# A change to a kernel

A Trainium2 kernel in Tile. Each change is traced through the code before it is run; then its result is given, and at the end why.

## The inputs

From the reference program:

~~~python
D_MODEL = 1024
BATCH = 1
SEQ = 2048
DEPTH = 2
DEC_BATCH = 1
DEC_SEQ = 64
PAST_LEN = 256
CHUNK = 64
HEAD_DIM = 64
N_HEADS_A = 16
N_KV_A = 2
WINDOW_A = 128
PAST_CHUNKS_A = WINDOW_A // CHUNK
N_HEADS_B = 16
PAST_CHUNKS_B = 8
REL_CLIP_B = 128
T5_BUCKETS = 32
T5_MAX_DIST = 128
WIDTH_A = N_HEADS_A * HEAD_DIM
WIDTH_B = N_HEADS_B * HEAD_DIM
IN_A = 2 * WIDTH_A + 2 * N_KV_A * HEAD_DIM
IN_B = 2 * WIDTH_B + 2 * N_HEADS_B * HEAD_DIM
EPS = 1e-6
NEG_INF = -1e30
kernel_name = 'hybrid_streaming_swa_sink_chunkband_step'
_drawn_inputs = setup_inputs
def setup_inputs(seed: int = 0) -> dict:
    key = jax.random.key(seed)
    ks = jax.random.split(key, 20)
    f32 = jnp.float32
    la = min(WINDOW_A, PAST_LEN)
    lb = min(PAST_CHUNKS_B * CHUNK, PAST_LEN)
    nrm = lambda k, shape, s=1.0: (jax.random.normal(k, shape, f32) * s).astype(f32)
    return {
        'x_prompt': nrm(ks[0], (BATCH, SEQ, D_MODEL)),
        'x_sample': nrm(ks[1], (DEC_BATCH, DEC_SEQ, D_MODEL)),
        'cache_k_a': nrm(ks[2], (DEC_BATCH, la, N_KV_A, HEAD_DIM)),
        'cache_v_a': nrm(ks[3], (DEC_BATCH, la, N_KV_A, HEAD_DIM)),
        'cache_k_b': nrm(ks[4], (DEC_BATCH, lb, N_HEADS_B, HEAD_DIM)),
        'cache_v_b': nrm(ks[5], (DEC_BATCH, lb, N_HEADS_B, HEAD_DIM)),
        't5_table': nrm(ks[6], (T5_BUCKETS, N_HEADS_A), 0.3),
        'norm_a': 1.0 + nrm(ks[7], (D_MODEL,), 0.02),
        'w_in_a': nrm(ks[8], (D_MODEL, IN_A), D_MODEL ** -0.5),
        'q_norm_a': 1.0 + nrm(ks[9], (HEAD_DIM,), 0.02),
        'k_norm_a': 1.0 + nrm(ks[10], (HEAD_DIM,), 0.02),
        'sinks_a': nrm(ks[11], (N_HEADS_A,), 0.5),
        'w_out_a': nrm(ks[12], (WIDTH_A, D_MODEL), WIDTH_A ** -0.5),
        'norm_b': 1.0 + nrm(ks[13], (D_MODEL,), 0.02),
        'w_in_b': nrm(ks[14], (D_MODEL, IN_B), D_MODEL ** -0.5),
        'q_norm_b': 1.0 + nrm(ks[15], (HEAD_DIM,), 0.02),
        'k_norm_b': 1.0 + nrm(ks[16], (HEAD_DIM,), 0.02),
        'rel_bias_b': nrm(ks[17], (N_HEADS_B, 2 * REL_CLIP_B + 1), 0.3),
        'w_out_b': nrm(ks[18], (WIDTH_B, D_MODEL), WIDTH_B ** -0.5),
    }
def setup_inputs(seed=0):
    import zlib
    import numpy as np
    out = dict(_drawn_inputs(seed))
    spreads = {}
    factors = {'t5_table': 2.804,
     'norm_a': 2.834,
     'q_norm_a': 8.0,
     'sinks_a': 64.0,
     'norm_b': 2.726,
     'q_norm_b': 8.0,
     'rel_bias_b': 4.377}
    for name, (base, spread) in spreads.items():
        noise = np.random.default_rng([zlib.crc32(name.encode()), seed]).standard_normal(out[name].shape)
        drawn = base * np.exp(spread * noise) if base else spread * noise
        out[name] = __import__('jax').numpy.asarray(drawn.astype(out[name].dtype))
    for name, factor in factors.items():
        out[name] = (out[name] * factor).astype(out[name].dtype)
    return out
~~~

## The kernel

This version passes the check below. Parts that the changes do not touch are left out, as marked.

~~~python
import math
from contextlib import ExitStack
import concourse.bass as bass
import concourse.tile as tile
from concourse import mybir
from concourse.masks import make_identity
from concourse._compat import with_exitstack
F32 = mybir.dt.float32
F32R = mybir.dt.float32r
F16 = mybir.dt.float16
I32 = mybir.dt.int32
AF = mybir.ActivationFunctionType
ALU = mybir.AluOpType
AX = mybir.AxisListType
P = 128
D = 1024
KC = 8
SEQ = 2048
TS = 64
TOK = SEQ + TS
UT = 256
NU = SEQ // UT
NT = SEQ // P
NO = 8
OT = TOK // NO
HD = 64
CA = 128
CB = 256
# ... lines 29 to 31 left out
WB = 3
XB = 4
XN = 7
EARLY = 3
MORE = 4.7
WN = 12
AVG_A = 5.02
AL, AP_ = 0.7, 4
BL, BP_ = 1.8, 4
FR = 0.6
KEEP = [1, 1] + [0] * (NU - 1)
PACE_B = 2.45
PACE_S = 2.9
# ... lines 45 to 50 stand in the diff
    tc: tile.TileContext,
    x0: bass.AP,
    x0_rows: bass.AP,
    w_kv_a: bass.AP,
    w_qg_a: bass.AP,
    w_o_a: bass.AP,
    w_in_b: bass.AP,
    w_o_b: bass.AP,
    norms: bass.AP,
    qk_gain: bass.AP,
    k_gain_row: bass.AP,
    sinks: bass.AP,
    t5_table: bass.AP,
    t5_onehot: bass.AP,
    rel_rev: bass.AP,
# ... lines 66 to 80 left out
):
    nc = tc.nc
    cp = ctx.enter_context(tc.tile_pool(name="cp", bufs=1))
    sb = ctx.enter_context(tc.tile_pool(name="sb", bufs=2))
    pp = ctx.enter_context(tc.tile_pool(name="pp", bufs=2, space=bass.MemoryType.PSUM))
    dr = ctx.enter_context(tc.tile_pool(name="dr", bufs=1, space=bass.MemoryType.DRAM))
    uid = [0]
    def const(shape, name, dt=F32):
        return cp.tile(shape, dt, tag=name, name=name)
    def t(tag, shape, bufs=2, dt=F32):
        uid[0] += 1
        return sb.tile(shape, dt, tag=tag, name=f"{tag}_{uid[0]}", bufs=bufs)
    def psum(tag, cols, bufs, pool=None):
        uid[0] += 1
        return (pool or pp).tile([P, cols], F32, tag=tag, name=f"{tag}_{uid[0]}", bufs=bufs)
    scores_pool = [None]
    psum_a = psum_b = lambda tag, cols, bufs: psum(tag, cols, bufs, scores_pool[0])
    load = nc.sync.dma_start
    store = nc.sync.dma_start
# ... lines 100 to 116 left out
    held = {}
# ... lines 118 to 132 left out
    S_W, C_B, G_B = (lambda h, i=i: scl[:, h, i : i + 1] for i in range(3))
# ... lines 134 to 142 left out
    def scan(i=None):
        if pending:
            j, raw = pending.pop()
# ... lines 146 to 149 left out
        if i is not None:
            raw = t("scan", [P, 512], 2)
            dst = raw if i < 80 else raw.rearrange("p (e c) -> p e c", e=2)
            behind(load(dst, scan_source(i)).ins, held["last"])
            pending.append((i, raw))
    def times(dst, a, c):
        nc.vector.tensor_scalar(dst, a, c, 1.0, op0=ALU.mult, op1=ALU.mult)
# ... lines 157 to 175 left out
    def everywhere(h, o):
        ps = psum("tp", 512, 1)
        nc.tensor.matmul(ps[:, 0:3], ones[0:1, 0:1].to_broadcast([1, P]), o, start=True, stop=True)
        nc.vector.tensor_copy(scl[:, h], ps[:, 0:3])
    def input_top(h):
        mv = most[:, 8 * h : 8 * h + 8]
        nc.vector.tensor_tensor(mv, mv, gain[:, 1, :], op=ALU.mult)
        largest(h, 8 * h, 8 * h + 8)
    def input_across(h):
        across(h, h + 1)
        e, r, o = row[:, 16:17], row[:, 17:18], row[:, 20:23]
# ... lines 187 to 193 stand in the diff
    def output_top():
        largest(8, 64, 80)
        largest(9, 80, 84)
    def output_across():
        across(8, 10)
        nc.vector.tensor_reduce(row[:, 10:11], row[:, 0:8], axis=AX.X, op=ALU.max)
        nc.vector.scalar_tensor_tensor(
            row[:, 9:10], row[:, 10:11], float(D), row[:, 9:10], op0=ALU.mult, op1=ALU.max
# ... lines 202 to 204 left out
        times(o[:, 0:1], r[:, 0:1], WB_)
        nc.vector.scalar_tensor_tensor(
            o[:, 1:2], r[:, 1:2], 8.0, r[:, 2:3], op0=ALU.mult, op1=ALU.mult
# ... lines 208 to 214 left out
    def scale_work(hp, u, e):
        at = 2 * u + e
# ... lines 217 to 278 left out
        load(near, bass.AP(tensor=src.tensor, offset=src.offset, ap=[[VL - 1, P], [1, 256]]))
# ... lines 280 to 293 left out
        load(b, bass.AP(tensor=src.tensor, offset=src.offset, ap=[[VL - 1, P], [P * VL, 4], [1, 256]]))
# ... lines 295 to 297 left out
    def copy_caches(i):
        dst, src, n = (
# ... lines 300 to 306 left out
    og = [dr.tile([P, KC, TOK], F32, tag=n, name=n) for n in ("oga", "ogb")]
# ... lines 308 to 313 left out
    class Background:
        def __init__(self):
            self.queue, self.anchors, self.cost, self.lazy = [], {}, 0.0, False
        def put(self, cost, fn, urgent=False, lazy=False, weights=False):
# ... lines 318 to 327 left out
        def anchor(self, *instructions):
            for r in instructions:
                self.anchors[r.ins.engine] = r.ins
# ... lines 331 to 347 left out
        def drain(self, budget, most=KC):
# ... lines 349 to 356 left out
        def share(self, least, parts, few):
            left = sum(it.weights for it in self.queue)
            self.drain(max(least, self.cost / parts), 1 if left <= few else 2)
    bg = Background()
    def load_weights(g, *specs, scale=None):
        dt = F32R if scale is None else F16
        chunks, raws = [], []
        for src, C in specs:
            J = 512 // C
            for c in range(KC // J):
                chunks.append((src[c // 2, :, J * (c % 2) : J * (c % 2 + 1), :], C, J, J * c))
        spare = 3 if len(specs) > 1 else 0
        def fetch():
# ... lines 370 to 376 stand in the diff
                rv = raw.rearrange("p (k c) -> p k c", k=J)
                held["w"] = load(rv, src).ins
                raws.append(rv)
        def split(i, w):
# ... lines 381 to 388 stand in the diff
                elif g is None:
                    nc.scalar.copy(wh, rv)
                    nc.vector.tensor_tensor(wl, rv, wh.bitcast(F32), op=ALU.subtract)
                else:
                    for j in range(J):
                        s = (gain[:, 0], scale)[g][:, k0 + j : k0 + j + 1]
                        r = nc.scalar.activation(wh[:, j, :], rv[:, j, :], AF.Identity, scale=s)
                        if C == 256:
                            held["wh"] = r.ins
                        nc.vector.scalar_tensor_tensor(
                            wl[:, j, :], rv[:, j, :], s, wide(wh[:, j, :]),
                            op0=ALU.mult, op1=ALU.subtract,
                        )
                fetch()
            return fn
        ws, todo = [], []
        for i, (_, C, J, k0) in enumerate(chunks):
# ... lines 406 to 418 left out
    def weights_of(w, k):
        wt, j = w[k]
        bg.run(wt.item)
        return wt.h[:, j, :], wt.l[:, j, :]
    def parts_of(xx, T, joint):
        if joint:
            return xx[:, : 4 * T].rearrange("p (k s) -> p k s", k=2), None
        v = xx[:, : 4 * T].rearrange("p (e k s) -> p e k s", e=2, k=2)
        return v[:, 0], v[:, 1]
    def load_act(
        src, o, T, squares=False, joint=False, lead=None, cache=None, cached=False, dt=F32R,
        rows=None, scale=None,
    ):
        x = Item()
        x.parts, x.items, x.squares, x.sum = [], [], [], []
# ... lines 434 to 439 stand in the diff
                held["last"] = load(wide(xx[:, : 4 * T]), kept(c)).ins
                x.parts.append(parts_of(xx, T, joint))
            return x
        def fetch():
            c = len(raws)
            if c < 4:
                raw = t("xraw", [P, 2 * OT], XB)
                rv = raw[:, : 2 * T].rearrange("p (k s) -> p k s", k=2)
                held["last"] = load(rv, src[:, 2 * c : 2 * c + 2, o : o + T]).ins
                raws.append(rv)
        def split(c):
            def fn():
# ... lines 452 to 458 stand in the diff
                    cast = nc.scalar.activation(hi, rv, AF.Identity, scale=scale)
                    nc.vector.scalar_tensor_tensor(lo, rv, scale, hi, op0=ALU.mult, op1=ALU.subtract)
                else:
                    if rows is not None:
                        (nc.vector, nc.gpsimd)[c % 2].tensor_tensor(
                            rv, rv, rows[:, :T].unsqueeze(1).to_broadcast([P, 2, T]), op=ALU.mult
                        )
                    cast = nc.scalar.copy(hi, rv)
                    nc.gpsimd.tensor_tensor(lo, rv, wide(hi), op=ALU.subtract)
                if not squares and "first" in held:
                    behind(cast.ins, held["square"])
                    if c:
                        behind(cast.ins, held["first"])
# ... lines 472 to 479 stand in the diff
        def square(c):
            def fn():
                s2 = t("res", [P, 2 * OT], 2)[:, : 2 * T].rearrange("p (k s) -> p k s", k=2)
                sq = nc.scalar.activation(s2, raws[c], AF.Square)
                if lead is not None and c > 0:
                    behind(sq.ins, held["wh"])
                held["square"] = sq.ins
                part = t("o1" if x.sum else "G", [P, 256])
                nc.vector.tensor_tensor(part[:, :T], s2[:, 0], s2[:, 1], op=ALU.add)
                if x.sum:
                    nc.vector.tensor_tensor(x.sum[0][:, :T], x.sum[0][:, :T], part[:, :T], op=ALU.add)
                else:
                    x.sum.append(part)
                fetch()
            return fn
        for _ in range(XB):
# ... lines 496 to 504 left out
    def token_scales(unit, x, ps):
# ... lines 506 to 509 left out
        _, T, tiles = unit
# ... lines 511 to 525 left out
    def token_rows(unit):
        _, T, tiles = unit
        ps = psum("tp", 512, 1)
        for i, (tt, _, _) in enumerate(tiles):
# ... lines 530 to 533 left out
        rows = t("rows", [P, UT], 1)
        nc.vector.tensor_scalar(rows[:, :T], ps[:, :T], HB, 1.0, op0=ALU.mult, op1=ALU.mult)
        return rows
    def row_scales(unit):
        _, T, tiles = unit
        w = len(tiles)
        tt = tiles[0][0]
        acc = t("ms", [P, 8])
        for i, (_, t0, n) in enumerate(tiles):
            r0 = (tt + i) * P
            for h in range(2):
                raw = t("xraw", [P, 2 * OT], XB)
# ... lines 546 to 556 left out
    def project(tile_, xc, w, C, res, ps=None):
        tt, t0, n = tile_
        ps = ps or psum("pj", 512, 2)
        for k in range(KC):
            wh, wl = weights_of(w, k)
# ... lines 562 to 576 left out
    def evacuate(layer, tt, n, ps, C, G, b=None):
# ... lines 578 to 588 left out
        for dst, src in pieces:
# ... lines 590 to 612 left out
    def evacuate_sample(hp, ps, g):
        a = t("pa", [P, 384], 4)
        lo, hi = halves
# ... lines 616 to 620 left out
        low = t("res", [P, 2 * OT], 2)[lo, 0:512]
        nc.scalar.activation(low, ps[hi], AF.Identity, scale=sc[hi])
# ... lines 623 to 630 left out
    def head_norm(n, src, spread=True):
# ... lines 632 to 652 left out
        def scale():
            fv = f[0][:n, :H]
            sv = src.rearrange("p (h d) -> p h d", d=HD)
            nc.vector.tensor_tensor(sv, sv, fv.unsqueeze(2).to_broadcast([n, H, HD]), op=ALU.mult)
        return [bg.put(0.15 * H, squares, True), bg.put(0.1 * H, scale, True)]
    def gate(n, g):
        def fn():
            W = g.shape[1]
            e = t("sq", [P, 256], 2)
            nc.scalar.activation(e[:n, :W], g, AF.Tanh, scale=0.5)
            nc.vector.scalar_tensor_tensor(g, e[:n, :W], 1.0, g, op0=ALU.add, op1=ALU.mult)
        return [bg.put(0.3, fn)]
    def split_v(n, src, vt):
        sv = src.rearrange("p (h d) -> p h d", d=HD)
        nc.scalar.copy(vt[:n, :, 0:HD], sv)
        nc.gpsimd.tensor_tensor(vt[:n, :, HD:P], sv, vt[:n, :, 0:HD].bitcast(F32), op=ALU.subtract)
    def store_kv(layer, rows, kn, v, kdst, vdst):
# ... lines 670 to 677 stand in the diff
    VT = t("values", [P, NT, 2, P], 1, F32R)
    KSA = const([P, CB + TS], "KSA", F32R)
    KSB = const([P, CB + TS], "KSB", F32R)
    VS = const([P, 3, 2, P], "VS", F32R)
    def split_to(dst_hi, dst_lo, src, scale=None):
        if scale is None:
            a = nc.scalar.copy(dst_hi, src)
            b = nc.vector.tensor_tensor(dst_lo, src, wide(dst_hi), op=ALU.subtract)
        else:
            a = nc.scalar.activation(dst_hi, src, AF.Identity, scale=scale)
            b = nc.vector.scalar_tensor_tensor(
# ... lines 689 to 694 stand in the diff
        load(raw[:, :C], ktsrc)
        if both:
            split_to(KSA[0:64, 0:C], KSA[64:128, 0:C], raw[0:64, :C])
            split_to(KSB[64:128, 0:C], KSB[0:64, 0:C], raw[64:128, :C])
        else:
            load(r2[0:64, :C], ktsrc[64:128, :])
            split_to(KSA[0:64, 0:C], KSA[64:128, 0:C], raw[0:64, :C])
            split_to(KSB[0:64, 0:C], KSB[64:128, 0:C], r2[0:64, :C])
        rvv = rv[:, : C].rearrange("p (c h d) -> p c h d", h=2, d=HD)
        load(rvv, vsrc)
        nt = C // P
        for c in range(nt):
            split_to(VS[:, c, :, 0:HD], VS[:, c, :, HD:P], rvv[:, c])
    def transpose(out, in_):
        n = in_.shape[0]
        nc.tensor.transpose(out, in_, ident[:n, :n])
# ... lines 711 to 713 left out
    turn = [0]
# ... lines 715 to 723 left out
    class Filler:
# ... lines 725 to 727 left out
        def add(self, prefetch, weights, gen, early=True):
# ... lines 729 to 731 left out
        def step(self):
            if self.gen is None:
# ... lines 734 to 741 left out
                if self.n + 1 < len(self.jobs):
                    nxt = self.jobs[self.n + 1]
# ... lines 744 to 746 left out
                if self.n + EARLY < len(self.jobs):
                    nxt = self.jobs[self.n + EARLY]
# ... lines 749 to 756 left out
            if not self.attending:
                bg.drain(FR * c)
# ... lines 759 to 763 left out
    finished = {}
    def layer_a():
# ... lines 766 to 768 left out
        def add_unit(qd, place, unit):
            u, T, tiles = unit
# ... lines 771 to 776 left out
            def prefetch():
# ... lines 778 to 780 left out
                cache = None if qd < KEEP[u] else xs[0]
# ... lines 782 to 796 left out
            def take_kv(it, ps):
                tt, t0, n = it.tile
                last = u == NU
# ... lines 800 to 807 left out
            def take_qg(it, ps):
                tt, t0, n = it.tile
# ... lines 810 to 812 left out
            def both(gens):
# ... lines 814 to 885 left out
        def keys(it):
            for q in it.knorm:
                bg.run(q)
            tt, t0, n = it.tile
            tp = psum_a("sa", 512, 4)[:, :n]
# ... lines 891 to 903 left out
        def turned(it, done):
            tp = psum("tp", 512, 1)
# ... lines 906 to 944 left out
        def scores(it):
# ... lines 946 to 949 left out
            tt, t0, n = it.tile
# ... lines 951 to 956 left out
            K = (KA, KB)[kv]
            if u == NU:
                K = (KSA, KSB)[kv]
                k0, nk, b0 = 0, CA + TS, 0
                it.vts = [(VS[:, 0, kv], P), (VS[:TS, 1, kv], TS)]
            elif tt == 0:
                k0, nk, b0 = 0, P, P
                it.vts = [(VT[:, 0, kv], P)]
            else:
                k0, nk, b0 = (tt - 1) * P, 2 * P, 0
# ... lines 967 to 969 left out
            for h in range(4):
                if h % 2 == 0:
                    S = psum_a("sa", 512, 4)
# ... lines 973 to 978 left out
            for j in range(2):
                p = t("p", [P, 640], 3)
                pv = p.rearrange("p (h k) -> p h k", h=2)
# ... lines 982 to 1003 left out
        def values(it):
            qd = it.qd
            tt, t0, n = it.tile
            ph = t("ph", [P, 5, 256], 2, F32R)
            pl = t("pl", [P, 5, 256], 2, F32R)
            hi, lo = [], []
            for c, (vt, kn) in enumerate(it.vts):
                PT = psum_a("sa", 512, 4)
                for h in range(4):
                    transpose(PT[:kn, h * n : (h + 1) * n], it.pe[h // 2][:n, h % 2, c * P : c * P + kn])
                hi.append(ph[:kn, 2 * c : 2 * c + 2, :].rearrange("p a b -> p (a b)")[:, : 4 * n])
                lo.append(pl[:kn, 2 * c : 2 * c + 2, :].rearrange("p a b -> p (a b)")[:, : 4 * n])
                bg.anchor(*split_to(hi[c], lo[c], PT[:kn, : 4 * n]))
            it.hi, it.lo = hi, lo
        def outputs(it):
            qd = it.qd
            tt, t0, n = it.tile
            hi, lo = it.hi, it.lo
            O = psum("o", 512, 1)
# ... lines 1023 to 1058 left out
                    outputs(items[i - 1])
                filler.to(end)
                assert i + 3 >= N or items[i + 3].ready
        return pipeline
    def gate_t(GT, n, scale=0.5):
        J = GT.shape[1]
        gt = t("gt", [P, 256], 1)
# ... lines 1066 to 1072 stand in the diff
        for hh, rows in enumerate(halves):
            nc.scalar.copy(o1v[rows], Ov[64:128, :, hh, :])
# ... lines 1075 to 1081 stand in the diff
        st.w, st.x, st.bias, st.emit = {}, {}, {}, {}
        def add_unit(hp, unit):
            u, T, tiles = unit
            it = Item()
            it.hp, it.unit, it.ready = hp, unit, False
            its.append(it)
            last = u == NU
            cols = slice(2 * hp * HD, (2 * hp + 2) * HD)
            def prefetch():
                for j in range(NO):
                    assert finished["x1", j] == 2 or j * OT >= u * UT + T
                rows = None if hp else token_rows(unit)
                st.x[hp, u] = x = load_act(
                    x1, u * UT, T, False, T == TS, None, xs[1], hp > 0, F16, rows
                )
                return x
            def weights(*m):
                if hp not in st.emit:
                    (st.w[hp],), _, st.emit[hp] = load_weights(1, (w_in_b[hp], 512), scale=gsb[:, hp])
                st.emit[hp](*m)
            def gen():
                xc = st.x.pop((hp, u))
# ... lines 1104 to 1110 stand in the diff
                    if last:
                        pr, sums = evacuate_sample(hp, out[0], it.gate[:, e])
                        it.prs.append(pr)
                        v, kn = pr[:n, 256:384], pr[n:, 0:128]
                        it.todo += [sums] + head_norm(P, pr[:, 0:128]) + gate(P, it.gate[:, e, 0:HD])
                        it.todo.append(
                            store_kv(1, slice(n, P), kn, v, kb_s[192:256, cols], vb_s[192:256, cols])
# ... lines 1118 to 1121 left out
                    pr = evacuate_b(hp, tt, out[0], it.gate[:, e])
                    it.prs.append(pr)
# ... lines 1124 to 1138 left out
        for hp in range(8):
            for unit in order:
                add_unit(hp, unit)
        def queries(it):
            for q in it.todo:
                bg.run(q)
            u, T, tiles = it.unit
# ... lines 1146 to 1148 left out
            tp = psum("tp", 512, 1)
            if u == NU:
                transpose(tp[:, 0:P], it.prs[0][:, 0:P])
                kd = [a[:, CB : CB + TS] for a in (KSA, KSB)]
                q1, q2 = ([QS[:, 2 * e + hh, hh * T : hh * T + T] for hh in range(2)] for e in range(2))
            else:
                for pr, (tt, t0, n) in zip(it.prs, tiles):
                    for j in range(2):
                        transpose(tp[:, j * T + t0 : j * T + t0 + n], pr[:n, j * P : (j + 1) * P])
                it.q1 = t("q1", [P, 2, UT], 2, F32R)
                it.q2 = low_queries().rearrange("p (h s) -> p h s", h=2)
                kd = [a[:, u * UT : (u + 1) * UT] for a in (KA, KB)]
                q1, q2 = ([q[:, hh] for hh in range(2)] for q in (it.q1, it.q2))
            qt = [tp[r, 0:T] for r in halves]
            kt = [tp[r, T : 2 * T] for r in halves]
# ... lines 1164 to 1172 stand in the diff
                        q2[hh][rows], qt[hh], qsc[rows, 1:2], q1[hh][rows].bitcast(F32),
                        op0=ALU.mult, op1=ALU.subtract,
                    )
                    nc.vector.scalar_tensor_tensor(
                        kd[hh][halves[1 - hh]], kt[hh], gk[rows], kd[hh][rows].bitcast(F32),
                        op0=ALU.mult, op1=ALU.subtract,
                    )
                    if it in its[-2:]:
                        nc.scalar.activation(
                            q1[hh][halves[1 - hh]], qt[hh], AF.Identity, scale=qsc[rows, 1:2]
                        )
                return fn
            it.todo = [bg.put(1.0, low(hh, rows), True) for hh, rows in enumerate(halves)]
        def scores(it, i, h):
            u, T, tiles = it.unit
            hp = it.hp
            if hp not in st.bias:
                st.bias[hp] = [bias_tile(1, 2 * hp + e) for e in range(2)]
            tt, t0, n = tiles[i]
            if i == 0 and h == 0:
                for q in it.todo:
                    bg.run(q)
# ... lines 1195 to 1201 stand in the diff
                n, nk, o, w = P, CB + TS, 0, 1
                nc.gpsimd.memset(p[:, nk : 3 * P], 0.0)
                for e in range(4):
                    nc.tensor.matmul(
                        S[:, :nk], QS[:, 2 * (e % 2) + e // 2], (KSA, KSB)[e // 2], start=e == 0, stop=e == 3
                    )
                soft = [(r, st.bias[hp][e][r, b0 : b0 + nk], 0) for e, (r, b0) in enumerate(zip(halves, (256, 320)))]
            else:
                kt0 = max(tt - 4, 0)
                K, k0, nk, w = (KA, KB)[h], kt0 * P, (tt - kt0 + 1) * P, 4
                near, b0 = max(nk - 256, 0), 640 - nk
                o = 512 - near
                for c0, c1 in ((0, near), (near, nk)):
                    if c0 == c1:
                        continue
                    kk = K[:, k0 + c0 : k0 + c1]
                    dst = S[:n, o + c0 : o + c1]
                    nc.tensor.matmul(dst, it.q1[:, h, t0 : t0 + n], kk, start=True, stop=False)
                    nc.tensor.matmul(dst, it.q2[:, h, t0 : t0 + n], kk, start=False, stop=True)
                soft = [(slice(0, n), st.bias[hp][h][:, b0 : b0 + nk], 2 * i + h)]
            for r, b, c in soft:
                mi = nc.vector.tensor_tensor_reduce(
# ... lines 1224 to 1234 stand in the diff
                if u == NU:
                    nc.gpsimd.tensor_tensor(
                        G[:, 0:HD], it.gate[:, 0, 0:HD], it.sm[:, 0:1].to_broadcast([P, HD]), op=ALU.mult
                    )
                    return
                for e in range(len(tiles)):
                    nc.gpsimd.tensor_tensor(
                        G[:n, e * P : (e + 1) * P].rearrange("p (h d) -> p h d", d=HD),
                        it.gate[:n, e].rearrange("p (h d) -> p h d", d=HD),
# ... lines 1244 to 1279 stand in the diff
                vs = VS[:, c].rearrange("p h d -> p (h d)")
                nc.tensor.matmul(O[:, 0:256], it.ph[0][:, c, 0:P], vs, start=c == 0, stop=False)
                nc.tensor.matmul(O[:, 0:256], it.pl[0][:, c, 0:P], vs, start=False, stop=c == 2)
            it.o = o = t("o1", [P, 256])[:, 0:HD]
            for hh, r in enumerate(halves):
                nc.scalar.copy(o[r], O[r, hh * P : hh * P + HD])
            for hh, r in enumerate(halves):
                nc.vector.tensor_tensor(o[r], O[r, hh * P + HD : (hh + 1) * P], o[r], op=ALU.add)
            nc.gpsimd.tensor_tensor(o, it.G[:, 0:HD], o, op=ALU.mult)
        def sample_turned(it):
            tp = psum("o", 512, 1)
            transpose(tp[0:HD, 0:P], it.o)
            o = t("o1", [P, 256])[:, 0:TS]
            for hh, r in enumerate(halves):
                nc.scalar.activation(o[r], tp[0:HD, hh * TS : (hh + 1) * TS], AF.Identity, scale=0.5)
            store(og[1][:, it.hp, SEQ:TOK], o)
            finished[1, NU] = finished.get((1, NU), 0) + 1
# ... lines 1297 to 1339 stand in the diff
            for q in Q2:
                zero(q[0:64, 256:512])
            filler.to(its[1].mark - 5.12)
# ... lines 1343 to 1349 stand in the diff
                c0 = filler.done
                end, near = c0 + (2 * PACE_S if sample else 4 * PACE_B), 1e9
                if x + 2 < len(its):
                    near = its[x + 2].mark
                    if its[x + 1].unit[0] == NU or its[x + 2].unit[0] == NU:
                        near += MORE
                    end = max(its[x + 2].mark, min(end, its[x + 3].mark - 1.0 if x + 3 < len(its) else end))
                def goal(s):
                    filler.to(c0 + min((end - c0) * s / (2 * len(heads)), (near - c0) * s / NS))
                for y, (i, h) in enumerate(heads):
# ... lines 1360 to 1373 stand in the diff
                    goal(2 * y + 2)
                    if not sample and y == QY and x + 1 < len(its):
# ... lines 1376 to 1389 stand in the diff
        if "sums" not in held:
            held["sums"] = t("row", [P, VL], 2)
        assert b <= 6 * P or "scored" in held
        if b <= cut:
            c = (a + 4 * P) % cut
            return BT[:, c : c + b - a]
        return held["sums"][:, a - cut : b - cut]
    def sum_squares(first, o, rv):
        s2 = t("p", [P, 640], 3)[:, : 2 * OT].rearrange("p (k s) -> p k s", k=2)
        nc.scalar.activation(s2, rv, AF.Square)
        ends = sorted({o, o + OT} | {x for x in (cut - 4 * P, cut) if o < x < o + OT})
        for a, b in zip(ends, ends[1:]):
            dst, x = sums(a, b), s2[:, :, a - o : b - o]
            nc.vector.tensor_tensor(dst, x[:, 0] if first else dst, x[:, 1], op=ALU.add)
            if not first:
                nc.vector.tensor_tensor(dst, dst, x[:, 0], op=ALU.add)
    def block_scales(o):
        tiles = [tt for tt in range(NT) if o < (tt + 1) * P <= o + OT]
# ... lines 1408 to 1411 left out
    def output_jobs(layer, half, xin, xout):
# ... lines 1413 to 1424 left out
        def add_unit(j):
# ... lines 1426 to 1434 left out
            def gen():
                oc = st.x.pop(j)
                w = st.w
                for m in range(4):
# ... lines 1439 to 1442 left out
                    for k in range(KC):
                        oh, ol = (a[:, k % 2, :] for a in oc.parts[k // 2])
                        wh, wl = (a[:, m * P : (m + 1) * P] for a in weights_of(w, k))
# ... lines 1446 to 1476 left out
    with tc.manual_schedule(engines={mybir.EngineType.PE}):
# ... lines 1478 to 1483 left out
        with tc.tile_pool(name="pa", bufs=4, space=bass.MemoryType.PSUM) as scores_pool[0]:
            attend_a()
        with tc.tile_pool(name="pb", bufs=2, space=bass.MemoryType.PSUM) as scores_pool[0]:
# ... lines 1487 to 1510 left out
def kernel(**inputs):
# ... lines 1512 to 1523 left out
    ins = {}
# ... lines 1525 to 1575 left out
    for name, arr in ins.items():
        arr = np.ascontiguousarray(arr)
        arrays[f"in_{name}_dram"] = arr
        args.append(
            nc.dram_tensor(f"in_{name}_dram", arr.shape, _mybir.dt.from_np(arr.dtype), kind="ExternalInput").ap()
        )
    for i, shape in enumerate(_OUTS):
        args.append(nc.dram_tensor(f"out_{i}_dram", shape, _mybir.dt.float32, kind="ExternalOutput").ap())
# ... lines 1584 to 1591 left out
~~~

## The check

Each version is built for the chip and then run in the instruction-level simulator with its race detector on. The run must end, and the outputs must be finite and agree with the reference within bounds. A version can fail by a data race, a semaphore race, a deadlock, NaN or inf, wrong values, a read of memory that it has not written, or a refusal by the build. The simulator fills memory that was never written with NaN and refuses most reads of bytes that still belong to an earlier tile. Tile gives a tile its slot at its first write; tiles of one tag take their slots in the order in which the code first writes them, while other ready work may be reordered; a deadlock over slots is found when the kernel is built.

## Change 1, to the kernel above

~~~diff
--- before.py
+++ after.py
@@ -45,6 +45,8 @@
 QY = 1
 NS = 4
 HB, WB_, PB, VB = 2.0 ** 10, 2.0 ** 14, 2.0 ** 14, 16.0
+LAG = 3
+HALF = 5 * 2 * P
 @with_exitstack
 def hybrid_encoder_kernel(
     ctx: ExitStack,
@@ -187,7 +189,7 @@
         powers(row[:, h : h + 1], e, r)
         times(o[:, 0:1], r, WB_)
         times(o[:, 1:2], e, 1 / (HB * WB_))
-        times(o[:, 2:3], e, 0.5 / (VB * PB))
+        times(o[:, 2:3], e, 0.5 / VB)
     def input_scales(h):
         everywhere(h, row[:, 20:23])
         nc.vector.tensor_scalar(gsb[:, h], gain[:, 1, :], S_W(h), 1.0, op0=ALU.mult, op1=ALU.mult)
@@ -370,7 +372,9 @@
             c = len(raws)
             if c < len(chunks):
                 src, C, J, _ = chunks[c]
-                if spare and c % 2 and c > WB:
+                if scale is not None:
+                    raw = t("wl", [P, 512], WN)
+                elif spare and c % 2 and c > WB:
                     raw = t("p", [P, 640], 3)[:, :512]
                 else:
                     raw = t("wraw", [P, 512], WB)
@@ -381,8 +385,12 @@
             def fn():
                 _, C, J, k0 = chunks[i]
                 rv = raws[i]
-                w.h = wh = t("wh", [P, J, C], WN, dt)
-                w.l = wl = t("wl", [P, J, C], WN, dt)
+                if scale is None:
+                    wh, wl = (t(x, [P, J, C], WN, dt) for x in ("wh", "wl"))
+                else:
+                    both = t("wh", [P, 2, C], WN, dt)
+                    wh, wl = both[:, 0:1], both[:, 1:2]
+                w.h, w.l = wh, wl
                 if g is None and scale is not None:
                     nc.scalar.activation(wh, rv, AF.Identity, scale=scale)
                     nc.vector.scalar_tensor_tensor(wl, rv, scale, wh, op0=ALU.mult, op1=ALU.subtract)
@@ -434,6 +442,20 @@
         raws = []
         def kept(c):
             return cache[:, o * 2 * KC + 4 * c * T : o * 2 * KC + 4 * (c + 1) * T]
+        def place(c):
+            if dt == F32R:
+                return t("xx", [P, 4 * OT], XN, dt)
+            if c % 2 == 0:
+                x.pair = t("xx", [P, 8 * OT], XN, dt)
+            return x.pair[:, 4 * T * (c % 2) : 4 * T * (c % 2 + 1)]
+        if cached and dt == F16:
+            for c in (0, 2):
+                xx = t("xx", [P, 8 * OT], XN, dt)
+                held["last"] = load(
+                    xx[:, : 8 * T], cache[:, o * 2 * KC + 4 * c * T : o * 2 * KC + 4 * (c + 2) * T]
+                ).ins
+                x.parts += [parts_of(xx[:, 4 * T * e : 4 * T * (e + 1)], T, joint) for e in range(2)]
+            return x
         if cached:
             for c in range(4):
                 xx = t("xx", [P, 4 * OT], XN, dt)
@@ -452,7 +474,7 @@
                 if len(raws) <= c:
                     bg.run(x.squares[c - XB])
                 rv = raws[c]
-                xx = t("xx", [P, 4 * OT], XN, dt)
+                xx = place(c)
                 xh, xl = parts = parts_of(xx, T, joint)
                 hi, lo = (xh[:, :, :T], xh[:, :, T:]) if joint else (xh, xl)
                 if scale is not None:
@@ -472,8 +494,13 @@
                     if c == 3:
                         held.pop("first")
                 x.parts.append(parts)
-                if cache is not None:
+                if cache is not None and dt == F32R:
                     store(kept(c), wide(xx[:, : 4 * T]))
+                elif cache is not None and c % 2:
+                    store(
+                        cache[:, o * 2 * KC + 4 * (c - 1) * T : o * 2 * KC + 4 * (c + 1) * T],
+                        x.pair[:, : 8 * T],
+                    )
                 if not squares:
                     fetch()
             return fn
@@ -670,8 +697,11 @@
         def fn():
             ko = t("ko", [P, 2 * HD], 1)
             nc.gpsimd.tensor_tensor(ko[rows], kn, kgr[rows, layer, :], op=ALU.mult)
-            store(kdst, ko[rows])
-            store(vdst, v)
+            if layer:
+                held["later"].append(lambda: (store(kdst, ko[rows]), store(vdst, v)))
+            else:
+                store(kdst, ko[rows])
+                store(vdst, v)
         return bg.put(0.1, fn)
     KA = const([P, SEQ], "KA", F32R)
     KB = const([P, SEQ], "KB", F32R)
@@ -689,6 +719,8 @@
                 dst_lo, src, scale, wide(dst_hi), op0=ALU.mult, op1=ALU.subtract
             )
         return a, b
+    def split_at(x, c):
+        return x[:, :c], x[:, c:]
     def load_cache(ktsrc, vsrc, C, both):
         st = t("res", [P, 2 * OT], 2)
         raw, r2, rv = st[:, 0:256], st[:, 128:256], st[:, 256:512]
@@ -1066,7 +1098,8 @@
         gtv = gt[:, : J * n].rearrange("p (j s) -> p j s", j=J)
         nc.scalar.activation(gtv, GT, AF.Identity, scale=scale)
         return gtv
-    def finish_pairs(Ov, gtv, n, dst):
+    held["later"] = []
+    def finish_pairs(Ov, gtv, n, dst, later=False):
         J = gtv.shape[1]
         o1 = t("o1", [P, 256])
         o1v = o1[:, : J * n].rearrange("p (j s) -> p j s", j=J)
@@ -1075,7 +1108,10 @@
         for hh, rows in enumerate(halves):
             nc.vector.tensor_tensor(o1v[rows], Ov[0:64, :, hh, :], o1v[rows], op=ALU.add)
         nc.gpsimd.tensor_tensor(o1v, gtv, o1v, op=ALU.mult)
-        store(dst, o1v)
+        if later:
+            held["later"].append(lambda: store(dst, o1v))
+        else:
+            store(dst, o1v)
     def layer_b():
         its = []
         st = Item()
@@ -1104,7 +1140,11 @@
                 it.prs, it.todo = [], []
                 it.gate = t("pb", [P, 2, P], 5)
                 if "VH" not in held:
-                    held["VH"] = t("values", [P, NT, 2, P], 1, F16)
+                    held["VH"], held["two"] = (
+                        x.rearrange("p (a b c) -> p a b c", b=2, c=P)
+                        for x in split_at(t("values", [P, 4 * NT * P], 1, F16), 2 * NT * P)
+                    )
+                    held["turn"] = 0
                 for e, (tt, t0, n) in enumerate(tiles):
                     out = []
                     c = yield from project((tt, t0, n), xc, st.w[hp], 512, out)
@@ -1164,9 +1204,11 @@
             for hh, rows in enumerate(halves):
                 nc.scalar.activation(q1[hh][rows], qt[hh], AF.Identity, scale=qsc[rows, 1:2])
                 nc.scalar.activation(kd[hh][rows], kt[hh], AF.Identity, scale=gk[rows])
-            if it not in its[-2:]:
+            def copies():
                 for hh, rows in enumerate(halves):
                     load(q1[hh][halves[1 - hh]].bitcast(F32), q1[hh][rows].bitcast(F32))
+            if it not in its[-2:]:
+                held["later"].append(copies)
             def low(hh, rows):
                 def fn():
                     nc.vector.scalar_tensor_tensor(
@@ -1195,7 +1237,6 @@
                 it.sm = t("sm", [P, 4], 3)
                 it.nm = t("nm", [P, 4], 3)
                 it.p, it.ph, it.pl = {}, {}, {}
-                it.base = 0 if u == NU else max(tt - 4, 0)
             S = psum_b("sb", 1024, 2)
             it.p[i, h] = p = t("p", [P, 640], 3)
             if u == NU:
@@ -1224,11 +1265,18 @@
                     out=p[r, :nk], in0=S[r, o : o + nk], in1=b,
                     op0=ALU.add, op1=ALU.min, scale=1.0, scalar=3e38, accum_out=it.nm[r, c : c + 1],
                 )
+            if u != NU:
+                nc.vector.tensor_scalar(
+                    it.nm[:, c : c + 1], it.nm[:, c : c + 1], math.log(PB), 1.0,
+                    op0=ALU.add, op1=ALU.mult,
+                )
             ex = nc.scalar.activation(
                 p[:n, :nk], p[:n, :nk], AF.Exp,
                 scale=-1.0, bias=it.nm[:n, c : c + 1], accum_out=it.sm[:n, c : c + 1],
             )
             bg.anchor(mi, ex)
+            if u != NU:
+                parts(it, i, h, p, nk // P)
             if c == w - 1:
                 nc.vector.reciprocal(it.sm[:n, :w], it.sm[:n, :w])
                 it.G = G = t("G", [P, 256])
@@ -1244,36 +1292,38 @@
                         it.sm[:n, 2 * e : 2 * e + 2].unsqueeze(2).to_broadcast([n, 2, HD]),
                         op=ALU.mult,
                     )
-        def values(it, i, h, short):
-            u, T, tiles = it.unit
-            tt, t0, n = tiles[i]
+        def parts(it, i, h, p, m):
+            held["turn"] = r = (held["turn"] + 1) % 3
+            it.two = it.two if i or h else {}
+            it.two[i, h] = two = held["two"][:, 5 * r : 5 * r + m]
+            pv = p.rearrange("p (c q) -> p c q", q=P)[:, :m]
+            hi = nc.scalar.copy(two[:, :, 0, :], pv)
+            lo = nc.gpsimd.tensor_tensor(two[:, :, 1, :], pv, two[:, :, 0, :], op=ALU.subtract)
+            bg.anchor(hi, lo)
+        def turn_p(it, i, h):
             if i == 0:
-                it.ph[h], it.pl[h] = (
-                    t(x, [P, 5, 256], 2, F32R if u == NU else F16) for x in ("ph", "pl")
-                )
-            if u == NU:
-                n, m, kb = P, 3, 0
-            else:
-                kt0 = max(tt - 4, 0)
-                m, kb = tt - kt0 + 1, kt0 - it.base
+                it.ph[h] = t(("ph", "pl")[h], [P, 2 * HALF], 2, F16)
+            two = it.two[i, h].rearrange("p c l q -> p (c l q)")
+            m = two.shape[1]
+            nc.sync.dma_start_transpose(
+                it.ph[h][:, HALF * i : HALF * i + m].rearrange("p (c q) -> p c q", q=P), two
+            )
+        def sample_values(it):
+            it.ph[0], it.pl[0] = ph, pl = [t(x, [P, 5, 256], 2, F32R) for x in ("ph", "pl")]
             PT = psum_b("sb", 1024, 2)
             PTv = PT.rearrange("p (c x) -> p c x", x=P)
-            for c in range(m):
-                transpose(PTv[:, (kb + c) % 5, :n], it.p[i, h][:n, c * P : (c + 1) * P])
-                if short:
-                    short.pop(0)()
-            while short:
-                short.pop(0)()
-            bg.anchor(*split_to(
-                it.ph[h][:, :m, t0 : t0 + n], it.pl[h][:, :m, t0 : t0 + n], PTv[:, :m, :n],
-                None if u == NU else PB,
-            ))
+            for c in range(3):
+                transpose(PTv[:, c, :], it.p[0, 0][:, c * P : (c + 1) * P])
+            bg.anchor(*split_to(ph[:, :3, 0:P], pl[:, :3, 0:P], PTv[:, :3, :]))
         def then(it, i, h):
             if it.unit[0] == NU:
-                return [([], lambda: sample_outputs(it)), ([], lambda: sample_turned(it))]
+                return [
+                    (1, lambda: sample_values(it)), (2, lambda: sample_outputs(it)), (3, lambda: sample_turned(it)),
+                ]
+            todo = [(1, lambda: turn_p(it, i, h))]
             if i == len(it.unit[2]) - 1:
-                return [products(it, h)]
-            return []
+                todo.append((LAG, lambda: products(it, h)))
+            return todo
         def sample_outputs(it):
             O = psum("o", 512, 1)
             for c in range(3):
@@ -1297,43 +1347,44 @@
         def products(it, h):
             u, T, tiles = it.unit
             ta, tb = tiles[0][0], tiles[1][0]
-            VH = held["VH"]
-            full = [(VH[:, kt, h], kt - it.base, 0, UT) for kt in range(max(tb - 4, 0), ta + 1)]
-            short = [(VH[:, ta - 4, h], ta - 4 - it.base, 0, P)] if ta >= 4 else []
-            short.append((VH[:, tb, h], (tb - it.base) % 5, P, UT))
-            last = len(full) - 1
-            def product(x, low, start=False, stop=False):
-                vt, c, q0, q1_ = x
-                p = (it.ph, it.pl)[low][h]
-                nc.tensor.matmul(it.O[:, h * T + q0 : h * T + q1_], vt, p[:, c, q0:q1_], start=start, stop=stop)
-            def begin():
-                if h == 0:
-                    it.O = psum("o", 512, 1)
-                product(full[0], 0, start=True)
-                product(short[0], 0)
-            def rest():
-                if h == 1:
-                    n = tiles[0][2]
-                    GT = psum("tp", 512, 1)
-                    for e, (_, t0, _) in enumerate(tiles):
-                        transpose(GT[:, t0 : t0 + n], it.G[:n, e * P : (e + 1) * P])
-                    gt = gate_t(GT[:, :T].rearrange("p (j s) -> p j s", j=1), T, G_B(it.hp))
-                for y, x in enumerate(full):
-                    if y:
-                        product(x, 0)
-                    product(x, 1, stop=y == last)
-                if h == 1:
-                    finish_pairs(
-                        it.O[:, : 2 * T].rearrange("p (j e s) -> p j e s", j=1, e=2),
-                        gt,
-                        T,
-                        og[1][:, it.hp : it.hp + 1, u * UT : u * UT + T],
+            ka, kb = max(ta - 4, 0), max(tb - 4, 0)
+            if h == 0:
+                it.O = psum("o", 512, 1)
+            def moving(kt, low):
+                if kt > ta:
+                    return it.ph[h][:, HALF + 2 * P * (kt - kb) + P * low :][:, :P], P, UT
+                c = it.ph[h][:, 2 * P * (kt - ka) + P * low :][:, :P]
+                if kt < kb:
+                    return c, 0, P
+                return (
+                    bass.AP(
+                        tensor=c.tensor, offset=c.offset,
+                        ap=[c.ap[0], [HALF - 2 * P * (kb - ka), 2], c.ap[-1]],
+                    ),
+                    0, UT,
+                )
+            for kt in [kb] + [k for k in range(ka, tb + 1) if k != kb]:
+                for low in range(2):
+                    x, q0, q1_ = moving(kt, low)
+                    nc.tensor.matmul(
+                        it.O[:, h * T + q0 : h * T + q1_], held["VH"][:, kt, h], x,
+                        start=kt == kb and not low, stop=kt == tb and low == 1,
                     )
-                    finished[1, u] = finished.get((1, u), 0) + 1
-            between = [begin]
-            for x in short:
-                between += [lambda x=x, low=low: product(x, low) for low in range(2) if (x, low) != (short[0], 0)]
-            return between, rest
+            if h == 0:
+                return
+            n = tiles[0][2]
+            GT = psum_b("sb", 1024, 2)
+            for e, (_, t0, _) in enumerate(tiles):
+                transpose(GT[:, t0 : t0 + n], it.G[:n, e * P : (e + 1) * P])
+            gt = gate_t(GT[:, :T].rearrange("p (j s) -> p j s", j=1), T, G_B(it.hp))
+            finish_pairs(
+                it.O[:, : 2 * T].rearrange("p (j e s) -> p j e s", j=1, e=2),
+                gt,
+                T,
+                og[1][:, it.hp : it.hp + 1, u * UT : u * UT + T],
+                True,
+            )
+            finished[1, u] = finished.get((1, u), 0) + 1
         def pipeline():
             filler.attending = False
             bg.lazy = True
@@ -1343,7 +1394,15 @@
             queries(its[0])
             filler.to(its[1].mark)
             filler.attending = True
-            prev, todo = None, []
+            todo, step = [], 0
+            def due(at):
+                later, held["later"] = held["later"], []
+                for fn in later:
+                    fn()
+                now = [fn for d, fn in todo if d <= at]
+                todo[:] = [(d, fn) for d, fn in todo if d > at]
+                for fn in now:
+                    fn()
             for x, it in enumerate(its):
                 sample = it.unit[0] == NU
                 heads = [(0, 0)] if sample else [(i, h) for h in range(2) for i in range(2)]
@@ -1360,14 +1419,10 @@
                     scores(it, i, h)
                     bg.share(BL, BP_, KC)
                     goal(2 * y + 1)
-                    short, nxt = todo.pop(0) if todo else ([], None)
-                    if prev is not None:
-                        values(*prev, short)
-                        bg.share(BL, BP_, KC)
-                        todo += then(*prev)
-                    prev = it, i, h
-                    if nxt is not None:
-                        nxt()
+                    due(step)
+                    bg.share(BL, BP_, KC)
+                    todo += [(step + d, fn) for d, fn in then(it, i, h)]
+                    step += 1
                     if sample and x + 1 < len(its):
                         queries(its[x + 1])
                         near = 1e9
@@ -1376,14 +1431,11 @@
                         queries(its[x + 1])
                         near = 1e9
                 assert x + 2 >= len(its) or its[x + 2].ready
-            values(*prev, [])
-            todo += then(*prev)
             while todo:
                 filler.to(filler.done + 2.6)
-                short, nxt = todo.pop(0)
-                for fn in short:
-                    fn()
-                nxt()
+                due(step)
+                step += 1
+            due(step)
         return pipeline
     cut = 15 * P
     def sums(a, b):
~~~

### Trace

1. Hunks in order.
- `LAG`, `HALF` = 1280 elements.
- `times(o[:, 2:3], e, 0.5 / VB)`: G_B loses the 1/PB factor.
- Scaled weights: the raw goes to tag "wl", and hi and lo share one "wh" tile [P, 2, C] F16.
- `load_act`: for F16, two chunks share one "xx" tile [P, 8·OT], with paired cache loads and stores.
- `store_kv`: layer-1 stores go to `held["later"]`.
- `split_at` is added.
- `finish_pairs`: optional deferred store.
- "values": one F16 tile split into VH and `two`, plus `held["turn"]`.
- `queries`: the q1 half-to-half copies become a deferred `copies`.
- `scores`: drops `it.base`, adds log(PB) to nm, calls `parts`.
- `values` becomes `parts`, `turn_p` (DMA transpose) and `sample_values`; `then` returns (delay, fn) pairs.
- `products` reads the transposed layout; GT moves from "tp" to "sb".
- `pipeline`: `due(step)` runs deferred work; the tail is rewritten.

2. Scale. nm gains log(PB), so p is at most 2^14 = 16384, inside F16 range. The row sums carry PB, and so does the reciprocal's inverse in G. O carries PB·VB, G carries 1/PB, G_B carries 0.5/VB: PB cancels. The sample branch skips the log, and its output uses scale 0.5 without G_B. Consistent.

3. Sizes. "values": 4·16·128 F16 = 16384 bytes; VT [16, 2, 128] F32R is also 16384. "ph"/"pl": 2·1280·2 = 5120 bytes, equal to 5·256·4. "xx": 8·264·2 = 4224, equal to 4·264·4. "wh" at C = 512: 2·512·2 = 2048, and the raw in "wl" is 512·4 = 2048. With C = 512, J = 1, so `both[:, 0:1]` matches rv. The specs of the output weights are among lines left out.

4. Ring `two`: r is in 0..2, and slots 5r..5r+m−1 end at 14 of 16. `parts` at step s writes slot r; `turn_p` for it is issued in `due(s+1)`, after `parts` of step s+1 wrote the next slot. The slot is rewritten at s+3, traced after the transpose's read, so Tile orders that write behind the DMA. The transpose is issued from SP on 2-byte data into SBUF, with 128 partitions and blocks of 128, as the Trainium skill's DMA page asks. Every transpose printed here comes from the same queue, so the two-stream corruption that page warns of has no second stream here.

5. `moving`. For ta = 6, tb = 7: ka = 2, kb = 3. kt = 2 gives 128 columns at offset 0. kt = 3 gives offset 256 with a step of 1280 − 256 = 1024 to reach 1280, where the second tile's chunk 0 (kt = 3) lies. kt = 7 gives 1280 + 2·128·4 = 2304, ending at 2560 with low. For ta = 0, tb = 1: kb = ka = 0, step 1280, right. The first matmul (kt = kb, low = 0) covers all UT columns of its h and has start=True. At h = 1, start clears the bank's bits, but group h = 0 had stopped and only adds its own columns, so no sum is lost. Arithmetic closes.

6. Lifetimes. Up to the first sample unit, item x is at steps 4x..4x+3: h = 0 transposes at 4x+1 and 4x+2, product at 4x+4; h = 1 product at 4x+6. "ph" of item x+1 begins at 4x+5 with two buffers. Each product follows its transposes in trace order.

7. Deferred stores. `finish_pairs` appends its store, and `finished[1, u]` rises before that store is traced at the next `due`. Could an og load be traced between? The job order is in lines left out, so this stays undecided. The K/V stores only need a later `due`, and the final `due(step)` flushes whatever is still deferred. No printed line shows a fault there.

8. q1, the remaining deferral. Who writes both halves?
- `nc.scalar.activation(q1[hh][rows], ...)` writes partitions 0–63 of q1[0] and 64–127 of q1[1].
- The other halves were written by `load(q1[hh][halves[1 - hh]]..., q1[hh][rows]...)` inside `queries`. That load now sits in `copies`, and `held["later"].append(copies)` only records it.
- `low` writes q2 and kd, and writes the other half of q1 only when `it in its[-2:]`.

The reader is `nc.tensor.matmul(dst, it.q1[:, h, t0 : t0 + n], kk, ...)`, which takes all 128 partitions.

9. When does `copies` run? Only `due` takes from `held["later"]`, and the loop body is `scores(it, i, h)`, `bg.share`, `goal(2 * y + 1)`, `due(step)`. For a prompt item followed by another item, `queries(its[x+1])` is called at y = QY = 1, after that step's `due`. `due` at y = 2 then issues the copies two steps before `scores` of item x+1. That middle case is sound.

10. First trip: `queries(its[0])` comes before the loop; then `filler.to(its[1].mark)`, `filler.attending = True`, and the definition of `due`, not a call. With x = 0, y = 0, `scores(its[0], 0, 0)` is traced before `due(0)`. Could `bg.run(q)` over `it.todo` fill the gap? It runs `low`, which by step 8 does not write that half for its[0]. So if its[0] is a prompt unit, the first score matmul reads partitions 64–127 of q1[:, 0], which nothing has written under this tile.

11. Could `order` (left out) avoid this by starting with the sample? Then its[0] reads QS. After its single step, `if sample and x + 1 < len(its): queries(its[x + 1])` runs after that step's `due`, and the next step opens with `scores(its[1], 0, 0)`, again before any `due`. its[1] is then a prompt unit with q1 tile [P, 2, UT] half written. So every order meets the gap by the first or second item. It recurs after each sample unit that another item follows, as in at least seven of the eight head pairs, unless that item is one of the last two.

12. Does Tile repair it? Dependencies follow trace order: the matmul is traced before the copy, so the copy becomes a write after a read and waits behind the matmul. PE is also held to a manual schedule. No reordering puts the copy first, and there is no race, since the pair is ordered, only the wrong way. The half therefore holds fill, or an earlier tile's bytes, on each schedule.

13. Weighing. Step 7 is possible only on unseen lines; steps 2–6 close. Steps 10–12 are certain: the first prompt score in layer B after a `queries` with no `due` between reads an unwritten half of q1. Expected: the simulator stops at, or picks up NaN from, that read; a read of unwritten bytes is the first thing met, before any comparison of values.

Verdict before the run: it reads memory that it has not written, or goes out of bounds (chance of passing: 4 in 100).

### Result

The version read memory that it had not written, or went out of bounds.

~~~text
RuntimeError: Attempt to read data for sbuf tensor q1_2395_11822 (id: 1834) accessed memory that's potentially conflicting with
  - q1_1989_9054 (line 94, id: 1530)
~~~

## Trying a fix

Steps 10 and 11 found this: `q1_2395` is the half-written query tile, `q1_1989` the earlier tile still owning those bytes. This repair traces `copies` before the next `scores`; flushing after the two early `queries` calls keeps the deferral elsewhere.

~~~diff
--- before.py
+++ after.py
@@ -1392,12 +1392,15 @@
                 zero(q[0:64, 256:512])
             filler.to(its[1].mark - 5.12)
+            def flush():
+                later, held["later"] = held["later"], []
+                for fn in later:
+                    fn()
             queries(its[0])
+            flush()
             filler.to(its[1].mark)
             filler.attending = True
             todo, step = [], 0
             def due(at):
-                later, held["later"] = held["later"], []
-                for fn in later:
-                    fn()
+                flush()
                 now = [fn for d, fn in todo if d <= at]
                 todo[:] = [(d, fn) for d, fn in todo if d > at]
@@ -1426,4 +1429,5 @@
                     if sample and x + 1 < len(its):
                         queries(its[x + 1])
+                        flush()
                         near = 1e9
                     goal(2 * y + 2)
~~~

Every query tile that relies on `copies` now has both halves written in trace order before its first score matmul; the mid-item call still has the `due` at y = 2. No tile is added, and deferred stores only move earlier. The remaining risk is a hidden fault: `finished[1, u]` still rises before its store is traced, so an output job in left-out lines might load too soon, and the new transposed layout has not yet been compared with the reference. Chance of passing: 77 in 100.

The patched version passed the check.

The run confirms that tracing `copies` ahead of both exposed `scores` calls suffices; the patched version was not run on a chip. It is a cure: the missing writes now precede the read. It gives up the deferral at those two calls, for any stores waiting there too. Each `flush()` was not tested alone, and the pass does not settle every order of `finished[1, u]` and its store.

## Why change 1 failed

The rule is that Tile orders accesses as traced, so a write first traced after a read cannot supply that read. Before the change, the `load` stood inside `queries` itself and was therefore traced before any `scores` of that item.

A chip would be harmed: by the code's order the matmul contracts over stale partitions and gives wrong scores. The rule on old bytes comes from the message and the stated check.

The trace in hindsight. The verdict before the run was right. Steps 8 to 12 decided it, and they hold: the half of `q1` left to `copies`, and `scores` traced ahead of the first `due`.

Step 11 rests on `order`, which is left out, but it covers both cases. In the sample-first case `copies` also fills half of the `QS` slices, so the gap would open with that first item already; the step's conclusion is unchanged. Step 12's alternative of fill or an earlier tile's bytes is settled for the reported read: an earlier `q1` tile. Whether that is step 10's call or step 11's stays open. Step 7's doubt about the deferred `store` against later reads rested on left-out lines; the patched version keeps that deferral, with `flush` only adding earlier points, and passes.

To carry over. When a change puts any of a tile's writes on a deferred list, check for every call that fills the list that those writes are traced before the first read that needs them, especially for the prologue and for branches placed after the usual emptying point.
